# A change to a kernel

A Trainium2 kernel in Tile. Each change is traced through the code before it is run; then its result is given, and at the end why.

## The inputs

From the reference program:

~~~python
D_MODEL = 1024
BATCH = 1
SEQ = 256
DEPTH = 2
MEM_LEN = 256
D_RG = 1024
RG_BLOCKS = 4
RG_BLOCK = D_RG // RG_BLOCKS
RG_C = 8.0
CONV_W = 4
D_ML = 1024
ML_HEADS = 4
ML_HEAD_DIM = D_ML // ML_HEADS
ML_CHUNK = 128
D_XA = 1024
XA_HEADS = 4
XA_HEAD_DIM = D_XA // XA_HEADS
N_BRANCH = 3
N_IN = 2 * D_RG + 2 * D_ML + 2 * ML_HEADS + D_XA + N_BRANCH * D_MODEL
D_FF = 3584
N_EXPERTS = 8
TOP_K = 2
MOE_BLOCK = 128
N_DENSE = (DEPTH + 1) // 2
N_MOE = DEPTH // 2
EPS = 1e-6
GRID_W = 64
CTX_LEN = 256
HEAD_DIM = 64
ROPE_BASE = 10000.0
NORM_EPS = 1e-6
NEG_INF = -1e30
Q_BLOCK = 128
DIFF_HEADS = 4
DIFF_WIDTH = DIFF_HEADS * 2 * HEAD_DIM
NA_HEADS = 8
NA_WIDTH = NA_HEADS * HEAD_DIM
NA_MAX_ROWS = 8
NA_COLS = 16
AB_Q_COLS = DIFF_WIDTH + NA_WIDTH
AB_IN = 3 * DIFF_WIDTH + 3 * NA_WIDTH
AB_OUT = DIFF_WIDTH + NA_WIDTH
GQA_HEADS = 16
GQA_KV_HEADS = 4
GQA_GROUP = GQA_HEADS // GQA_KV_HEADS
SWA_WINDOW = 128
C_Q_COLS = GQA_HEADS * HEAD_DIM
C_KV_COLS = GQA_KV_HEADS * HEAD_DIM
def setup_inputs(seed=0):
    out = dict(first_inputs(seed))
    for name, value in second_inputs(seed + 1).items():
        if name != "x":
            out[name + "_2"] = value
    return out
def setup_inputs(seed=0):
    import zlib
    import numpy as np
    out = dict(_drawn_inputs(seed))
    spreads = {}
    factors = {'rg_b_a': 8.0,
     'rg_b_x': 4.862,
     'ml_b_i': 64.0,
     'mem_norm_g': 7.4,
     'norm_g_2': 8.0,
     'diff_lambda_2': 8.0,
     'diff_sub_g_2': 8.0,
     'na_rpb_2': 8.0,
     'attn_sinks_2': 8.0,
     'final_g_2': 32.132}
    for name, (base, spread) in spreads.items():
        noise = np.random.default_rng([zlib.crc32(name.encode()), seed]).standard_normal(out[name].shape)
        drawn = base * np.exp(spread * noise) if base else spread * noise
        out[name] = jnp.asarray(drawn.astype(out[name].dtype))
    for name, factor in factors.items():
        out[name] = (out[name] * factor).astype(out[name].dtype)
    return out
~~~

## The kernel

This version passes the check below. Parts that the changes do not touch are left out, as marked.

~~~python
import math
from contextlib import ExitStack
import numpy as np
import concourse.bass as bass
from concourse import mybir
F32 = mybir.dt.float32
F32R = mybir.dt.float32r
I32 = mybir.dt.int32
U32 = mybir.dt.uint32
AF = mybir.ActivationFunctionType
OP = mybir.AluOpType
AX = mybir.AxisListType
D = 1024
S = 256
KT = 8
EPS = 1e-6
NEG = -1e30
# ... lines 18 to 23 stand in the diff
        "norm_g_2", "diff_sub_g_2", "final_g_2"]
DIRECT = ["w_in", "rg_w_a", "rg_w_x", "ml_w_q", "ml_w_k", "ml_w_v", "ml_b_i", "ml_b_f", "w_kv", "w_br_rg",
          "w_br_ml", "w_br_xa", "w_out", "ffn_w1", "ffn_w3", "ffn_w2", "router_w", "router_b", "moe_w1",
          "moe_w3", "moe_w2", "c_2", "c_ctx_2", "w_in_ab_2", "w_out_ab_2", "diff_lambda_2", "na_rpb_2", "w_in_c_2",
          "w_out_c_2", "attn_sinks_2", "ffn_w1_2", "ffn_w3_2", "ffn_w2_2"]
def constants():
    p = np.arange(128)
    parts = {}
    parts["ident"] = np.eye(128)
# ... lines 33 to 40 left out
    late = {}
    first, parts = parts, late
    parts["slots"] = np.broadcast_to(np.arange(256), (128, 256))
# ... lines 44 to 67 left out
    at, tables = {}, []
    for group in (first, late):
# ... lines 70 to 73 left out
        tables.append(np.ascontiguousarray(np.concatenate(list(group.values()), axis=1).astype(np.float32)))
    return at, tables
class Kernel:
    def __init__(self, tc, A, shapes, out, const_at, stop=None):
        self.tc, self.nc, self.A, self.out, self.const_at, self.stop = tc, tc.nc, A, out, const_at, stop
# ... lines 79 to 83 left out
    def vec(self, name, *idx):
        off, shape = self.vec_at[name]
        lead = shape[:-1]
        per = shape[-1] // 128
        flat = 0
        for i, n in enumerate(lead):
            flat = flat * n + (idx[i] if i < len(idx) else 0)
        return self.vecs[:, off + flat * per: off + (flat + 1) * per]
    def const(self, name):
        off, n = self.const_at[name]
        return self.consts[:, off:off + n]
    def load(self, src, nk, n, k0=0, c0=0):
        raw = self.rawp.tile([128, 2048], F32, name="raw")
        v = raw[:, :nk * n].rearrange("p (k n) -> p k n", k=nk)
        self.nc.sync.dma_start(v, src[k0 * 128:(k0 + nk) * 128, c0:c0 + n].rearrange("(k p) n -> p k n", p=128))
        return v
    def split(self, view, a, b):
        nc = self.nc
        hi = self.hip.tile([128, a, b], F32R, name="hi", tag="hi")
        lo = self.lop.tile([128, a, b], F32R, name="lo", tag="lo")
        nc.scalar.copy(hi, view)
        nc.vector.tensor_sub(lo, view, hi.bitcast(F32))
        return hi, lo
    def bank(self, tag="a"):
        return self.psum.tile([128, 2, 256], F32, name="ps_" + tag, tag=tag)
    def big(self, name, dt=F32):
        return self.actp.tile([128, KT, S], dt, name=name, tag="big")
    def act_pair(self, name):
        return self.big(name + "h", F32R), self.big(name + "l", F32R)
    def proj(self, out, w, x, nk=KT, start=True, stop=True, skip=False):
# ... lines 114 to 116 left out
        for k in range(nk):
            for b in (xh, xl):
                nc.tensor.matmul(out, wh[:, k, :], b[:, k, :], start=start and n == 0, stop=False,
                                 skip_group_check=skip)
                n += 1
        for k in range(nk):
            nc.tensor.matmul(out, wl[:, k, :], xh[:, k, :], start=False, stop=stop and k == nk - 1,
                             skip_group_check=skip)
    def proj2(self, src, c0, x, tag="a"):
        ps = self.bank(tag)
        raw = self.load(src, KT, 256, c0=c0)
        for f in range(2):
            w = self.split(raw[:, :, f * 128:(f + 1) * 128], KT, 128)
            self.proj(ps[:, f, :], w, x)
        return ps
# ... lines 132 to 138 stand in the diff
        nc.vector.tensor_scalar(t[0].bitcast(I32), v.bitcast(I32), 1, None, op0=OP.arith_shift_right)
        nc.vector.tensor_scalar(t[0].bitcast(I32), t[0].bitcast(I32), -1, 0x5f3759df, op0=OP.mult, op1=OP.add)
        for _ in range(steps):
            nc.vector.tensor_mul(t[1], t[0], t[0])
            nc.vector.scalar_tensor_tensor(t[1], t[1], -0.5, v, op0=OP.mult, op1=OP.mult)
            nc.vector.scalar_tensor_tensor(t[0], t[1], 1.5, t[0], op0=OP.add, op1=OP.mult)
        return t[0]
    def spread(self, cols):
        nc = self.nc
        ps = self.bank("b")
        for t in range(2):
            dg = self.work.tile([128, 128], F32, name="diag", bufs=2)
            nc.vector.tensor_scalar(dg, self.ident, cols[:, t:t + 1], None, op0=OP.mult)
# ... lines 152 to 157 stand in the diff
            sq = self.pair("sq")
            nc.scalar.activation(sq, x[:, 2 * j:2 * j + 2, :], AF.Square)
            for i in range(2):
                for t in range(2):
                    nc.tensor.matmul(ps[:, 0, t:t + 1], sq[:, i, t * 128:(t + 1) * 128], self.ones[:, 0:1],
# ... lines 163 to 169 stand in the diff
        rstd = self.rms(x)
        rb = rstd[:, None, :].to_broadcast([128, 2, S])
        for j in range(4):
            xg = self.pair("xg")
            for i in range(2):
                f = 2 * j + i
                nc.vector.tensor_scalar(xg[:, i, :], x[:, f, :], g[:, f:f + 1], None, op0=OP.mult)
            nc.vector.tensor_mul(xg, xg, rb)
            s2 = slice(2 * j, 2 * j + 2)
            if shift is None:
                nc.scalar.copy(hi[:, s2, :], xg)
                nc.vector.tensor_sub(lo[:, s2, :], xg, hi[:, s2, :].bitcast(F32))
            else:
                for i in range(2):
                    f = 2 * j + i
                    nc.scalar.activation(hi[:, f, :], xg[:, i, :], AF.Identity, bias=shift[:, f:f + 1])
                    nc.vector.scalar_tensor_tensor(lo[:, f, :], xg[:, i, :], shift[:, f:f + 1],
                                                   hi[:, f, :].bitcast(F32), op0=OP.add, op1=OP.subtract)
        return hi, lo
    def log1p_exp_neg(self, out2, u, shape):
        nc = self.nc
        t = [self.row()[0:shape[0], 0:shape[1]] for i in range(3)]
        nc.vector.tensor_scalar(t[0], u, 2.0, None, op0=OP.add)
# ... lines 193 to 196 left out
        for k in (15, 13, 11, 9, 7, 5, 3):
            nc.vector.scalar_tensor_tensor(t[2], t[2], 1.0 / k, t[1], op0=OP.add, op1=OP.mult)
        nc.vector.scalar_tensor_tensor(out2, t[2], 1.0, t[0], op0=OP.add, op1=OP.mult)
    def setup(self):
        nc, A = self.nc, self.A
        self.vecs = self.persist.tile([128, self.n_vec], F32, name="vecs")
        self.consts = self.persist.tile([128, A["consts"].shape[1]], F32, name="consts")
        self.x = self.persist.tile([128, KT, S], F32, name="x")
# ... lines 205 to 207 left out
        self.ident, self.ones, self.eps = self.const("ident"), self.const("ones"), self.const("eps")
# ... lines 209 to 213 left out
    def tables(self):
# ... lines 215 to 226 left out
        nc.scalar.activation(t[0], t[0], AF.Exp, scale=-1.0)
        self.log1p_exp_neg(t[1], t[0], [128, 16])
        nc.vector.tensor_scalar(t[0], lam, -1.0, 0.0, op0=OP.mult, op1=OP.max)
        nc.vector.scalar_tensor_tensor(t[2], t[1], 2.0, t[0], op0=OP.mult, op1=OP.add)
# ... lines 231 to 234 left out
    def conv(self, pad, w, b, g, out):
        nc = self.nc
        for i in range(2):
            f = 2 * g + i
            nc.vector.tensor_scalar(out[:, i, :], pad[:, i, 3:3 + S], w(3)[:, f:f + 1], b[:, f:f + 1],
                                    op0=OP.mult, op1=OP.add)
            for k in range(3):
                nc.vector.scalar_tensor_tensor(out[:, i, :], pad[:, i, k:k + S], w(k)[:, f:f + 1], out[:, i, :],
                                               op0=OP.mult, op1=OP.add)
    def padded(self, ps):
        pad = self.b1.tile([128, 2, S + 4], F32, name="pad", bufs=2)
        self.nc.gpsimd.memset(pad[:, :, 0:3], 0.0)
        self.nc.scalar.copy(pad[:, :, 3:3 + S], ps)
        return pad
    def block_w(self, names, l, g):
        ts = []
        for n in names:
            t = self.b1.tile([128, 2, 256], F32, name="bd", bufs=4)
            self.nc.sync.dma_start(t, self.A[n][l, g].rearrange("(k p) n -> p k n", p=128))
            ts.append(t)
# ... lines 255 to 257 left out
        ps = self.bank()
# ... lines 259 to 263 left out
    def gate_rows(self, l, h):
        nc, W = self.nc, self.work
        raw = W.tile([128, KT, 8], F32, name="ifw", bufs=1)
        nc.sync.dma_start(raw, self.A["w_in"][l, :, 4096:4104].rearrange("(k p) n -> p k n", p=128))
        hi = W.tile([128, KT, 8], F32R, name="ifh", bufs=1)
        lo = W.tile([128, KT, 8], F32R, name="ifl", bufs=1)
        nc.scalar.copy(hi, raw)
        nc.vector.tensor_sub(lo, raw, hi.bitcast(F32))
        r = {n: self.row()[0:4, :] for n in ("i", "f", "u", "lp")}
        ps = self.bank("b")
        for j in range(2):
            self.proj(ps[0:4, j, :], (hi[:, :, 4 * j:4 * j + 4], lo[:, :, 4 * j:4 * j + 4]), h)
# ... lines 276 to 278 left out
        nc.scalar.activation(r["u"], r["u"], AF.Exp, scale=-1.0)
        self.log1p_exp_neg(r["lp"], r["u"], [4, S])
        nc.vector.tensor_scalar(r["f"], r["f"], 0.0, None, op0=OP.min)
        nc.vector.scalar_tensor_tensor(r["f"], r["lp"], -2.0, r["f"], op0=OP.mult, op1=OP.add)
        r.update({n: self.row()[0:4, :] for n in ("F", "a")})
        r.update({n: self.b1.tile([128, S], F32, name="row_" + n, bufs=1)[0:4, :] for n in ("M", "em")})
        ones = self.ones[0:4, :]
        nc.vector.tensor_tensor_scan(r["F"], ones, r["f"], 0.0, OP.mult, OP.add)
# ... lines 287 to 289 left out
        nc.vector.tensor_tensor_scan(r["M"], zero, r["a"], 0.0, OP.add, OP.max)
        nc.vector.tensor_add(r["F"], r["F"], r["M"])
        nc.scalar.activation(r["em"], r["F"], AF.Exp, scale=-1.0)
        pt = self.bank("b")
        for j in range(2):
            nc.tensor.transpose(pt[:, 0, 4 * j:4 * j + 4], r["a"][:, j * 128:(j + 1) * 128], self.ident[0:4, 0:4])
# ... lines 296 to 298 left out
    def tok2(self, src, c0, x):
        nc = self.nc
        ps = self.bank()
        raw = self.load(src, KT, 256, c0=c0)
        xh, xl = x
        ws = [self.split(raw[:, 4 * q:4 * q + 4, :], 4, 256) for q in range(2)]
        for t in range(2):
            ts = slice(t * 128, (t + 1) * 128)
# ... lines 307 to 323 left out
        ps = self.bank("b")
# ... lines 325 to 330 left out
        nc.vector.tensor_reduce(mx, ps, axis=AX.X, op=OP.max)
# ... lines 332 to 369 left out
        nc.scalar.activation(th, c, AF.Tanh, scale=0.5)
# ... lines 371 to 393 left out
        ps = self.bank("b")
# ... lines 395 to 451 left out
        py = self.proj2(w_in, 1024 + g * 256, h)
# ... lines 453 to 455 left out
        nc.scalar.activation(y2, y2, AF.Tanh, scale=math.sqrt(2.0 / math.pi) * 0.044715)
        nc.vector.scalar_tensor_tensor(ge, y2, 1.0, py, op0=OP.add, op1=OP.mult)
# ... lines 458 to 481 left out
    def rg_c(self, st, g, y):
        nc = self.nc
        ge, xc, tr, a = st[g]
        nc.scalar.activation(tr, tr, AF.Sqrt, scale=-1.0)
# ... lines 486 to 488 left out
        for j in range(2):
            nc.vector.tensor_tensor_scan(hs[:, j, :], a[:, j, :], xc[:, j, :], 0.0, OP.mult, OP.add)
        nc.vector.scalar_tensor_tensor(hs, hs, 0.25, ge, op0=OP.mult, op1=OP.mult)
        s2 = slice(2 * g, 2 * g + 2)
        nc.scalar.copy(y[0][:, s2, :], hs)
        nc.vector.tensor_sub(y[1][:, s2, :], hs, y[0][:, s2, :].bitcast(F32))
    def gate(self, st, l, b, h, j):
# ... lines 496 to 499 left out
        for q in range(2):
            f = l * 24 + b * 8 + 2 * j + q
            nc.scalar.activation(t[:, q, :], pg[:, q, :], AF.Tanh, scale=0.5, bias=hb[:, f:f + 1])
        st[j] = t
    def merge(self, st, l, b, y, merged, j):
# ... lines 505 to 507 left out
        s2 = slice(2 * j, 2 * j + 2)
        if b == 2:
            nc.vector.scalar_tensor_tensor(merged[:, s2, :], t, 1.0, pp, op0=OP.add, op1=OP.mult)
        else:
            nc.vector.scalar_tensor_tensor(t, t, 1.0, pp, op0=OP.add, op1=OP.mult)
            nc.vector.tensor_add(merged[:, s2, :], merged[:, s2, :], t)
    def memory(self, l):
        m = self.big("mem")
        self.nc.sync.dma_start(m, self.A["mem_t"].rearrange("(k p) t -> p k t", p=128))
        return self.norm(m, self.vec("mem_norm_g", l), "mn")
    def mixer(self, l, mn):
        nc = self.nc
        h = self.norm(self.x, self.vec("norm_mix_g", l), "h")
# ... lines 521 to 533 left out
        merged = self.big("merged")
        rows = self.bank("b")
        self.gate(G, l, 2, h, 0)
        self.xa_c(X, 3, yx)
        for g in range(4):
            if g < 3:
                self.ml_a(M, l, h, g + 1)
                self.gate(G, l, 2, h, g + 1)
# ... lines 542 to 549 left out
        for g in range(4):
            self.gate(G, l, 1, h, g)
# ... lines 552 to 559 left out
        for g in range(4):
            self.gate(G, l, 0, h, g)
# ... lines 562 to 565 left out
        for j in range(4):
            s2 = slice(2 * j, 2 * j + 2)
            nc.scalar.activation(m[0][:, s2, :], merged[:, s2, :], AF.Copy, scale=0.5)
            nc.vector.scalar_tensor_tensor(m[1][:, s2, :], merged[:, s2, :], 0.5, m[0][:, s2, :].bitcast(F32),
                                           op0=OP.mult, op1=OP.subtract)
        for j in range(4):
            self.add_x(0, j, self.proj2(self.A["w_out"][l], 256 * j, m))
    def ffn(self, hs, w1, w3, w2, ff, add, ada=0):
        nc, W = self.nc, self.work
# ... lines 575 to 578 left out
        def up(u):
            r1, r3 = self.load(w1, KT, 256, c0=u * 256), self.load(w3, KT, 256, c0=u * 256)
            ps = [(self.bank(), self.bank()) for _ in hs]
            for q, r in ((0, r1), (1, r3)):
                for f in range(2):
                    w = self.split(r[:, :, f * 128:(f + 1) * 128], KT, 128)
# ... lines 585 to 587 left out
            for s in range(len(hs)):
                p1, p3 = ps[s]
                t = self.pair("gt")
                nc.scalar.activation(t, p1, AF.Tanh, scale=0.5)
                nc.vector.scalar_tensor_tensor(t, t, 1.0, p1, op0=OP.add, op1=OP.mult)
                nc.vector.scalar_tensor_tensor(t, t, 0.5, p3, op0=OP.mult, op1=OP.mult)
                gh, gl = self.pair("gh", F32R), self.pair("gl", F32R)
                nc.scalar.copy(gh, t)
                nc.vector.tensor_sub(gl, t, gh.bitcast(F32))
                gs[u].append((gh, gl))
        def down(u):
            nonlocal accs
            r2 = self.load(w2, 2, D, k0=2 * u)
            ws = [self.split(r2[:, k:k + 1, :], 1, D) for k in range(2)]
            for s in range(len(hs)):
# ... lines 603 to 607 left out
                for k in range(2):
                    wh, wl = ws[k]
                    for f in range(8):
                        o = accs[f // 2][:, f % 2, :]
                        st = fresh and k == 0 and f % 2 == 0
                        fs = slice(f * 128, (f + 1) * 128)
                        nc.tensor.matmul(o, wh[:, 0, fs], gh[:, k, :], start=st, stop=False, skip_group_check=True)
                        nc.tensor.matmul(o, wh[:, 0, fs], gl[:, k, :], start=False, stop=False, skip_group_check=True)
                        nc.tensor.matmul(o, wl[:, 0, fs], gh[:, k, :], start=False, stop=(end and k == 1),
                                         skip_group_check=True)
                if end:
                    for j in range(4):
                        add(s, j, accs[j])
        for u in range(n + 1):
            if u < n:
                up(u)
            if u:
                down(u - 1)
            self.ada(ada)
# ... lines 627 to 652 stand in the diff
                nc.vector.tensor_scalar(one[i][:, t, :], lg[:, t, :], top[:, t, i:i + 1], None, op0=OP.is_equal)
                nc.vector.tensor_tensor_scan(cum[:, t, :], self.ones[:, 0:NE], one[i][:, t, :], 0.0, OP.mult, OP.add)
            nc.vector.scalar_tensor_tensor(one[i], cum, 1.0, one[i], op0=OP.is_equal, op1=OP.mult)
            if i == 0:
                nc.vector.tensor_scalar(cum, one[0], -1.0, 1.0, op0=OP.mult, op1=OP.add)
                nc.vector.tensor_mul(lg, lg, cum)
                nc.vector.scalar_tensor_tensor(lg, one[0], -3e38, lg, op0=OP.mult, op1=OP.add)
        ex = self.moep.tile([128, 2, 2], F32, name="ex", bufs=1)
        nc.vector.tensor_sub(ex[:, :, 1], top[:, :, 1], top[:, :, 0])
        nc.scalar.activation(ex[:, :, 1], ex[:, :, 1], AF.Exp)
        nc.vector.tensor_scalar(ex[:, :, 0], ex[:, :, 1], 1.0, None, op0=OP.add)
        nc.vector.reciprocal(ex[:, :, 0], ex[:, :, 0])
        nc.vector.tensor_mul(ex[:, :, 1], ex[:, :, 1], ex[:, :, 0])
        nc.vector.tensor_add(mask, one[0], one[1])
        for t in range(2):
            nc.vector.tensor_scalar(gate[:, t, :], one[0][:, t, :], ex[:, t, 0:1], None, op0=OP.mult)
            nc.vector.scalar_tensor_tensor(gate[:, t, :], one[1][:, t, :], ex[:, t, 1:2], gate[:, t, :],
                                           op0=OP.mult, op1=OP.add)
        pp = self.bank("b")
        nc.tensor.matmul(pp[:, 0, 0:NE], self.const("before"), mask[:, 0, :], start=True, stop=True)
        nc.tensor.matmul(pp[:, 0, NE:2 * NE], self.const("before"), mask[:, 1, :], start=False, stop=False,
                         skip_group_check=True)
        nc.tensor.matmul(pp[:, 0, NE:2 * NE], self.ones[:, :128], mask[:, 0, :], start=False, stop=True,
                         skip_group_check=True)
        nc.vector.tensor_copy(pos, pp[:, 0, 0:2 * NE].rearrange("p (t e) -> p t e", t=2))
        for t in range(2):
            nc.tensor.matmul(pp[:, 1, 0:NE], self.ones[:, :128], mask[:, t, :], start=False, stop=(t == 1),
                             skip_group_check=True)
        count = self.moep.tile([128, NE + 1], I32, name="count", bufs=1)
# ... lines 682 to 704 stand in the diff
        for t in range(2):
            for j in range(2):
                e = e0 + j
                nc.vector.tensor_scalar(oh[:, t, j * 128:(j + 1) * 128], self.slots[:, base:base + 128],
                                        pos[:, t, e:e + 1], mask[:, t, e:e + 1], op0=OP.is_equal, op1=OP.mult)
        xg = self.act_pair("xg")
        for q in range(4):
            ps = self.bank("b")
            for i in range(2):
                f = slice((2 * q + i) * 128, (2 * q + i + 1) * 128)
                for t in range(2):
                    for p in range(2):
                        nc.tensor.matmul(ps[:, i, :], ht[p][:, t, f], oh[:, t, :], start=(t + p == 0),
                                         stop=(t + p == 2))
            s2 = slice(2 * q, 2 * q + 2)
            nc.scalar.copy(xg[0][:, s2, :], ps)
            nc.vector.tensor_sub(xg[1][:, s2, :], ps, xg[0][:, s2, :].bitcast(F32))
        return xg
    def expert(self, e, xg, off, mask, gate, pos, base=0):
        nc, W = self.nc, self.work
        w1, w3, w2 = (self.A[n][0, e] for n in ("moe_w1", "moe_w3", "moe_w2"))
        xs = [x[:, :, off:off + 128] for x in xg]
        flat = lambda p: p.rearrange("p a b -> p (a b)")
        og = self.pair("og")
        for t in range(2):
            nc.vector.tensor_scalar(og[:, t, 0:128], self.slots[:, base:base + 128], pos[:, t, e:e + 1],
                                    gate[:, t, e:e + 1], op0=OP.is_equal, op1=OP.mult)
        pt = self.bank("b")
        for t in range(2):
            nc.tensor.transpose(pt[:, 0, t * 128:(t + 1) * 128], og[:, t, 0:128], self.ident)
        gt = self.moep.tile([128, S], F32, name="sct", bufs=2)
        nc.scalar.copy(gt, pt[:, 0, :])
        ys = [self.bank("b") for _ in range(2)]
        prev = None
        def down(c, g):
            for q in range(2):
                raw = self.load(w2, 2, D, k0=4 * c + 2 * q)
                for k in range(2):
                    wh, wl = self.split(raw[:, k:k + 1, :], 1, D)
                    kk = 2 * q + k
                    for n in range(2):
                        o, ns = flat(ys[n]), slice(n * 512, (n + 1) * 512)
                        nc.tensor.matmul(o, g[0][:, kk, :], wh[:, 0, ns], start=(c + kk == 0), stop=False)
                        nc.tensor.matmul(o, g[1][:, kk, :], wh[:, 0, ns], start=False, stop=False)
                        nc.tensor.matmul(o, g[0][:, kk, :], wl[:, 0, ns], start=False, stop=(c == 6 and kk == 3))
        for c in range(7):
            hs = []
# ... lines 752 to 758 stand in the diff
                            kk = 4 * q + 2 * p + k
                            nc.tensor.matmul(o, xs[0][:, kk, :], wh[:, k, :], start=(kk == 0), stop=False)
                            nc.tensor.matmul(o, xs[1][:, kk, :], wh[:, k, :], start=False, stop=False)
                            nc.tensor.matmul(o, xs[0][:, kk, :], wl[:, k, :], start=False, stop=(kk == 7))
                hs.append(o)
            t = flat(self.pair("mt"))
            nc.scalar.activation(t, hs[0], AF.Tanh, scale=0.5)
            nc.vector.scalar_tensor_tensor(t, t, 1.0, hs[0], op0=OP.add, op1=OP.mult)
            nc.vector.scalar_tensor_tensor(t, t, 0.5, hs[1], op0=OP.mult, op1=OP.mult)
# ... lines 768 to 774 stand in the diff
            if prev is not None:
                down(c - 1, prev)
            prev = g
        down(6, prev)
        y = self.moep.tile([128, D], F32, name="y", bufs=2)
        for n in range(2):
            nc.scalar.copy(y[:, n * 512:(n + 1) * 512], flat(ys[n]))
        for j in range(4):
            ps = self.bank("b")
            for i in range(2):
                f = 2 * j + i
                nc.tensor.matmul(ps[:, i, :], y[:, f * 128:(f + 1) * 128], gt, start=True, stop=True)
# ... lines 787 to 802 stand in the diff
                self.expert(e + j, xg, 128 * j, mask, gate, pos)
    def ada_setup(self):
        nc = self.nc
        self.silu = {}
        for n in ("c_2", "c_ctx_2"):
            c = self.A[n]
            t = self.adap.tile([128, D], F32, name="silu_" + n, bufs=1)
            nc.sync.dma_start(t, bass.AP(tensor=c.tensor, offset=c.offset, ap=[[0, 128], [1, D]]))
            for i in range(2):
                v = t[:, 512 * i:512 * i + 512]
                u = self.adap.tile([128, 512], F32, name="prod", bufs=2)
                nc.scalar.activation(u, v, AF.Tanh, scale=0.5)
                nc.vector.scalar_tensor_tensor(v, u, 1.0, v, op0=OP.add, op1=OP.mult)
# ... lines 816 to 819 left out
        self.mod_part = {k: self.persist.tile([128, 2, 48], F32, name="modp_%s%d" % k) for k in keys}
        self.later = LATER
        self.ada_left = [(l, c) for l in range(2) for c in range(48)]
    def ada(self, n=1):
        nc = self.nc
        for _ in range(n):
            if not self.ada_left:
                break
# ... lines 828 to 834 stand in the diff
                            continue
                        pr = self.adap.tile([128, 512], F32, name="prod", bufs=2)
                        nc.gpsimd.tensor_mul(pr, raw, s[:, 512 * q:512 * q + 512])
                        nc.scalar.activation(pr, pr, AF.Copy, accum_out=self.mod_part[name, l][:, q, c:c + 1])
    def ada_end(self):
        nc = self.nc
        for (name, l), m in self.mod.items():
            n = 16 if name == "c_ctx_2" and l == 1 else 48
            p = self.mod_part[name, l]
            nc.vector.tensor_add(m[:, :n], p[:, 0, :n], p[:, 1, :n])
            nc.vector.tensor_add(m[:, :n], m[:, :n], self.vec("ada_b_2", l)[:, :n])
    def mods(self, s, l, j):
        return self.mod["c_ctx_2" if s == 0 else "c_2", l][:, 8 * j:8 * j + 8]
    def modulated(self, s, l, i, name):
        g = self.sec.tile([128, 8], F32, name="gmod", bufs=4)
        self.nc.vector.scalar_tensor_tensor(g, self.mods(s, l, 3 * i + 1), 1.0, self.vec("norm_g_2", l, i),
                                            op0=OP.add, op1=OP.mult)
        return self.norm(self.streams[s], g, name, shift=self.mods(s, l, 3 * i))
    def add_mod(self, s, l, i, j, ps):
        m, x = self.mods(s, l, 3 * i + 2), self.streams[s]
        for q in range(2):
            f = 2 * j + q
            self.nc.vector.scalar_tensor_tensor(x[:, f, :], ps[:, q, :], m[:, f:f + 1], x[:, f, :], op0=OP.mult,
                                                op1=OP.add)
    def multi(self, src, c0, xs):
        pss = [self.bank() for _ in xs]
        raw = self.load(src, KT, 256, c0=c0)
        for f in range(2):
            w = self.split(raw[:, :, f * 128:(f + 1) * 128], KT, 128)
# ... lines 864 to 866 left out
    def multi_tok(self, src, c0, xs):
        nc = self.nc
        raw = self.load(src, KT, 256, c0=c0)
        ws = [self.split(raw[:, 4 * q:4 * q + 4, :], 4, 256) for q in range(2)]
        out = []
        for xh, xl in xs:
            ps = self.bank()
            for t in range(2):
                ts = slice(t * 128, (t + 1) * 128)
                for k in range(KT):
# ... lines 877 to 879 left out
                    nc.tensor.matmul(ps[:, t, :], xh[:, k, ts], wl[:, k % 4, :], start=False, stop=(k == KT - 1))
            out.append(ps)
# ... lines 882 to 884 left out
    def rope(self, ps):
        nc = self.nc
        t, m = self.half_pair("rt"), self.half_pair("rp")
        nc.scalar.copy(t, ps)
        pr = self.bank("b")[:, 0, :]
        nc.tensor.matmul(pr, self.late["rot"], t, start=True, stop=True)
        nc.vector.tensor_mul(m, pr, self.late["sin"])
        nc.vector.tensor_mul(t, t, self.late["cos"])
        nc.vector.tensor_add(t, t, m)
        return t
    def half_pair(self, name):
        return self.sec.tile([128, S], F32, name=name, tag="half", bufs=3)
    def q_stack(self, src, out):
        nc = self.nc
        for b in range(2):
            a, o = slice(64 * b, 64 * b + 64), slice(64 - 64 * b, 128 - 64 * b)
            nc.scalar.copy(out[a, b, :], src[a, :])
            nc.vector.tensor_sub(out[o, b, :], src[a, :], out[a, b, :].bitcast(F32))
    def k_stack(self, src, out):
        nc = self.nc
        for b in range(2):
            a, o = slice(64 * b, 64 * b + 64), slice(64 - 64 * b, 128 - 64 * b)
            nc.scalar.copy(out[a, 0, b, :], src[a, :])
            nc.scalar.copy(out[o, 0, b, :], src[a, :])
            nc.vector.tensor_sub(out[a, 1, b, :], src[a, :], out[a, 0, b, :].bitcast(F32))
            nc.vector.tensor_sub(out[o, 1, b, :], src[a, :], out[a, 0, b, :].bitcast(F32))
    def v_stack(self, ps):
# ... lines 912 to 914 left out
        nc.scalar.copy(v[:, :, :, 0, :], src)
        nc.vector.tensor_sub(v[:, :, :, 1, :], src, v[:, :, :, 0, :].bitcast(F32))
        return v
    def score(self, out, q, b, t, k, first):
        for part in range(2):
            self.nc.tensor.matmul(out, q[:, b, t * 128:(t + 1) * 128], k[:, part, b, :], start=first and part == 0,
                                  stop=part == 1, skip_group_check=True)
    def attend(self, q, b, ks, vs, hv, put, more=None, sink=None):
# ... lines 923 to 925 left out
        def weigh():
# ... lines 927 to 950 left out
            for t in range(2):
                nc.scalar.activation(dst[t], srcs[t], AF.Exp, scale=0.125, bias=mx[:, t:t + 1],
# ... lines 953 to 959 left out
        def turn():
            st["pT"] = []
            for n in range(nk):
                pt = self.bank("b")
                for t in range(2):
                    for kk in range(2):
                        src = st["p"][t]
                        src = src[:, kk * 128:(kk + 1) * 128] if nk == 1 else src[:, n, kk * 128:(kk + 1) * 128]
                        nc.tensor.transpose(pt[:, kk, t * 128:(t + 1) * 128], src, self.ident)
                hi, lo = self.pair("pTh", F32R), self.pair("pTl", F32R)
                nc.scalar.copy(hi, pt)
                nc.vector.tensor_sub(lo, pt, hi.bitcast(F32))
                st["pT"].append((hi, lo))
        def gather():
            put(hv, lambda out, first: product(out, first))
        def product(out, first):
            n = 0
            for (hi, lo), v in zip(st["pT"], vs):
                for kk in range(2):
                    w = v[:, kk, hv].rearrange("p a d -> p (a d)")
                    for x in (hi, lo):
                        n += 1
                        nc.tensor.matmul(out, w, x[:, kk, :], start=first and n == 1, stop=n == 4 * nk,
                                         skip_group_check=True)
# ... lines 984 to 1001 left out
    def diff(self, s, q, ks, vs, f, dst):
# ... lines 1003 to 1005 left out
        def job(t):
# ... lines 1007 to 1041 left out
            def gather():
                if t == 0:
                    both["po"] = self.bank()
                po = both["po"]
                for kt in range(2 * nk):
                    nc.tensor.matmul(po[:, 0, t * 128:(t + 1) * 128], st["pT"][:, kt * 128:(kt + 1) * 128],
                                     vs[kt // 2][:, kt % 2, f * 128:(f + 1) * 128], start=(t + kt == 0),
                                     stop=(kt == 2 * nk - 1), skip_group_check=True)
                if t == 0:
                    return
                o, ss = self.half_pair("ot"), self.own("ss", 2)
                for i in range(2):
                    c = slice(i * 128, (i + 1) * 128)
                    nc.scalar.activation(o[:, c], po[:, 0, c], AF.Square, accum_out=ss[:, i:i + 1])
                nc.vector.tensor_scalar(ss, ss, 1.0 / 128, EPS, op0=OP.mult, op1=OP.add)
                r = self.rsqrt(ss, [128, 2])
                for i in range(2):
                    c = slice(i * 128, (i + 1) * 128)
                    nc.vector.tensor_scalar(o[:, c], po[:, 0, c], r[:, i:i + 1], None, op0=OP.mult)
                both["o"] = o
# ... lines 1062 to 1072 left out
        queue, live = [], []
# ... lines 1074 to 1094 left out
    def split_act(self, x, name):
        nc = self.nc
        hi, lo = self.act_pair(name)
# ... lines 1098 to 1117 left out
    def second_setup(self):
        nc, A = self.nc, self.A
        skip = self.const_at["slots"][1]
        tab = self.sec.tile([128, A["late"].shape[1] - skip], F32, name="late", bufs=1)
        nc.sync.dma_start(tab, A["late"][:, skip:])
        self.late = {n: tab[:, self.const_at[n][0] - skip:self.const_at[n][0] - skip + self.const_at[n][1]]
                     for n in ("cos", "sin", "rot", "flip", "namask", "swa")}
# ... lines 1125 to 1128 left out
        lt = self.sec.tile([128, 4, 64], F32, name="lam4", bufs=1)
# ... lines 1130 to 1147 left out
    def mixer_ab(self):
        nc, A = self.nc, self.A
# ... lines 1150 to 1153 left out
        def dense(kind, u, f):
            q0, k0, v0 = (256 * u + (0, 512)[kind], 256 * u + (1024, 2048)[kind], 256 * u + (1536, 2560)[kind])
# ... lines 1156 to 1179 left out
            def values():
                vals[kind, u] = []
                for ps in self.multi_tok(w, v0, hs):
                    if kind == 0:
                        v = self.att.tile([128, 2, 256], F32, name="vd", tag="vs", bufs=3)
                        nc.scalar.copy(v, ps)
                    else:
                        v = self.v_stack(ps)
                    vals[kind, u].append(v)
            for s in range(2):
                steps.append(lambda s=s: keys(s))
            for s in range(2):
                steps.append(lambda s=s: queries(s))
            if f == 0:
                steps.append(values)
            return steps
        def jobs(kind, u, f):
# ... lines 1197 to 1200 left out
            for s in range(2):
# ... lines 1202 to 1207 left out
                for b in range(2):
                    def more(ps, t, b=b):
                        nc.tensor.matmul(ps[:, 1, :], self.late["flip"], bias[:, t, b].rearrange("p i c -> p (i c)"),
                                         start=False, stop=True, skip_group_check=True)
                    out.append(self.attend(Q[g][s], b, ks, vs, 2 * f + b, put, more if s else None))
# ... lines 1213 to 1219 left out
    def mixer_c(self):
        nc, A = self.nc, self.A
        hs = [self.modulated(s, 1, 0, f"h{s}") for s in range(2)]
        w = A["w_in_c_2"][0]
        oT = self.big("o")
        swa = self.late["swa"].rearrange("p (a b) -> p a b", a=2)
        K, V, Q, raws = {}, [], {}, {}
        def keys(P, s):
            if s == 0:
                if P == 0:
                    raws["k"] = self.load(w, KT, 256, c0=1024)
                raws["kw"] = self.split(raws["k"][:, :, P * 128:(P + 1) * 128], KT, 128)
# ... lines 1232 to 1234 left out
            k = self.att.tile([128, 2, 2, S], F32R, name="ks", tag="ks", bufs=4)
            self.k_stack(self.rope(ps) if s else ps, k)
            K[P].append(k)
        def values():
            V.extend(self.v_stack(ps) for ps in self.multi_tok(w, 1280, hs))
        def queries(P, g):
            if g == 0:
                raws["q"] = [self.load(w, KT, 256, c0=512 * P + 256 * i) for i in range(2)]
            hi = self.hip.tile([128, KT, 128], F32R, name="hi", tag="hi")
            lo = self.lop.tile([128, KT, 128], F32R, name="lo", tag="lo")
            for i in range(2):
                src = raws["q"][i][:, :, 64 * g:64 * g + 64]
                c = slice(64 * i, 64 * i + 64)
                nc.scalar.copy(hi[:, :, c], src)
                nc.vector.tensor_sub(lo[:, :, c], src, hi[:, :, c].bitcast(F32))
            ps = self.bank()[:, 0, :]
            self.proj(ps, (hi, lo), hs[1])
            q = self.att.tile([128, 2, S], F32R, name="qc", tag="qc", bufs=8)
            self.q_stack(self.rope(ps), q)
            Q[P, g] = q
        def more(ps, t):
            c = slice(128 * (1 - t), 128 * (2 - t))
            nc.tensor.matmul(ps[:, 1, c], self.ident, swa[:, t, :], start=False, stop=True, skip_group_check=True)
        def jobs(P):
            out = []
            for i in range(2):
                for g in range(4):
# ... lines 1262 to 1265 left out
                    out.append(self.attend(Q[P, g], i, K[P], V, 2 * P + i, put, more, sink))
            return out
        step = lambda fn, *a: lambda: fn(*a)
        first = [step(keys, 0, s) for s in range(2)] + [step(queries, 0, g) for g in range(4)] + [values]
        second = [step(keys, 1, s) for s in range(2)] + [step(queries, 1, g) for g in range(4)]
        self.weave([(first, lambda: jobs(0)), (second, lambda: jobs(1))])
# ... lines 1272 to 1274 left out
    def second(self):
        tc, A = self.tc, self.A
        with ExitStack() as c1:
            self.sec = c1.enter_context(tc.tile_pool(name="sec", bufs=2))
            self.rawp = c1.enter_context(tc.tile_pool(name="rawp2", bufs=3))
            self.actp = c1.enter_context(tc.tile_pool(name="actp2", bufs=6))
            self.second_setup()
            with tc.tile_pool(name="att0", bufs=4) as self.att:
# ... lines 1283 to 1290 left out
            with tc.tile_pool(name="att1", bufs=4) as self.att:
# ... lines 1292 to 1303 left out
    def run(self):
        tc, A = self.tc, self.A
        with ExitStack() as ctx:
            pool = lambda name, bufs, **kw: ctx.enter_context(tc.tile_pool(name=name, bufs=bufs, **kw))
            self.persist = pool("persist", 1)
            self.hip = pool("hip", 4)
            self.lop = pool("lop", 4)
            self.work = pool("work", 2)
            self.psum = ctx.enter_context(tc.tile_pool(name="psum", bufs=4, space=bass.MemoryType.PSUM))
            self.phases()
            self.nc.sync.dma_start(self.out.rearrange("(k p) t -> p k t", p=128), self.x)
    def phases(self):
        self.setup()
        self.first()
# ... lines 1318 to 1329 stand in the diff
        self.renorm(self.vec("final_norm_g"))
        if self.stop == "b2x":
            return
        self.second()
        if not self.stop:
            self.renorm(self.vec("final_g_2"))
    def first(self):
        tc, A = self.tc, self.A
        with ExitStack() as c1:
            self.rawp = c1.enter_context(tc.tile_pool(name="rawp", bufs=4))
            self.actp = c1.enter_context(tc.tile_pool(name="actp", bufs=7))
            self.b1 = c1.enter_context(tc.tile_pool(name="b1", bufs=2))
            self.adap = c1.enter_context(tc.tile_pool(name="adap", bufs=2))
            self.tables()
            self.ada_setup()
            for l in range(2):
# ... lines 1346 to 1348 left out
                if l == 0:
                    h = self.norm(self.x, self.vec("norm_ffn_g", 0), "h")
# ... lines 1351 to 1355 left out
def arrays_of(inputs):
# ... lines 1357 to 1363 left out
    const_at, (arrays["consts"], arrays["late"]) = constants()
    return arrays, const_at
def build(nc, arrays, shapes, const_at, stop=None):
    import concourse.tile as tile
    A = {n: nc.dram_tensor(f"in_{n}_dram", a.shape, mybir.dt.from_np(a.dtype), kind="ExternalInput").ap()
         for n, a in arrays.items()}
    out = nc.dram_tensor("out_0_dram", (D, S), F32, kind="ExternalOutput").ap()
    with tile.TileContext(nc, schedule_with_timeline_sim=True) as tc:
        Kernel(tc, A, shapes, out, const_at, stop).run()
def kernel(**inputs):
# ... lines 1374 to 1376 left out
    arrays, const_at = arrays_of(inputs)
    build(nc, arrays, {n: np.asarray(inputs[n]).shape for n in VECS}, const_at)
    r = run_bass_kernel_spmd(nc, [{f"in_{n}_dram": a for n, a in arrays.items()}], core_ids=[0])
    return np.ascontiguousarray(r.results[0]["out_0_dram"].T)[None]
~~~

## The check

Each version is built for the chip and then run in the instruction-level simulator with its race detector on. The run must end, and the outputs must be finite and agree with the reference within bounds. A version can fail by a data race, a semaphore race, a deadlock, NaN or inf, wrong values, a read of memory that it has not written, or a refusal by the build. The simulator fills memory that was never written with NaN and refuses most reads of bytes that still belong to an earlier tile. Tile gives a tile its slot at its first write; tiles of one tag take their slots in the order in which the code first writes them, while other ready work may be reordered; a deadlock over slots is found when the kernel is built.

## Change 1, to the kernel above

~~~diff
--- before.py
+++ after.py
@@ -18,6 +18,7 @@
 D_FF = 3584
 HID = 2816
 NE = 8
+AHEAD = 6
 LATER = 100
 VECS = ["norm_mix_g", "conv_rg_w", "conv_rg_b", "rg_b_a", "rg_b_x", "rg_lambda", "conv_ml_w", "conv_ml_b",
         "ml_norm_g", "mem_norm_g", "b_merge", "norm_ffn_g", "final_norm_g", "ada_b_2",
@@ -132,7 +133,7 @@
     def row(self):
         return self.b1.tile([128, S], F32, name="r1", bufs=7)
     def pair(self, name, dt=F32):
-        return self.work.tile([128, 2, S], dt, name=name, tag="w2", bufs=12)
+        return self.work.tile([128, 2, S], dt, name=name, tag="w2", bufs=11)
     def rsqrt(self, v, shape, steps=3):
         nc = self.nc
         t = [self.work.tile([128, 8], F32, name=f"rq{i}", bufs=2)[0:shape[0], 0:shape[1]] for i in range(2)]
@@ -152,6 +153,8 @@
             nc.tensor.matmul(ps[:, 0, t * 128:(t + 1) * 128], self.ones[:, :128], dg, start=True, stop=True)
         return ps
     def rms(self, x):
+        return self.spread(self.rms_cols(x))[:, 0, :]
+    def rms_cols(self, x):
         nc = self.nc
         ps = self.bank("b")
         for j in range(4):
@@ -163,7 +166,7 @@
                                      start=(j + i + t == 0), stop=(j + i == 4), skip_group_check=True)
         ms = self.work.tile([128, 2], F32, name="ms", bufs=2)
         nc.vector.tensor_scalar(ms, ps[:, 0, 0:2], 1.0 / D, EPS, op0=OP.mult, op1=OP.add)
-        return self.spread(self.rsqrt(ms, [128, 2]))[:, 0, :]
+        return self.rsqrt(ms, [128, 2])
     def norm(self, x, g, name, shift=None):
         nc = self.nc
         hi, lo = self.act_pair(name)
@@ -627,26 +630,23 @@
     def add_x(self, s, j, ps):
         s2 = slice(2 * j, 2 * j + 2)
         self.nc.vector.tensor_add(self.x[:, s2, :], self.x[:, s2, :], ps)
-    def route(self, h):
+    def route(self, xg, r):
         nc, W = self.nc, self.work
-        rw = self.moep.tile([128, KT, NE], F32, name="rw", bufs=1)
-        nc.sync.dma_start(rw, self.A["router_w"][0].rearrange("(k p) e -> p k e", p=128))
-        rb = self.moep.tile([128, NE], F32, name="rb", bufs=1)
-        b = self.A["router_b"]
-        nc.sync.dma_start(rb, bass.AP(tensor=b.tensor, offset=b.offset, ap=[[0, 128], [1, NE]]))
+        rw, rb = self.rw, self.rb
         ps = self.bank("b")
-        for t in range(2):
-            for k in range(KT):
-                for i in range(2):
-                    nc.tensor.matmul(ps[:, 0, t * NE:(t + 1) * NE],
-                                     h[i][:, k, t * 128:(t + 1) * 128].bitcast(F32), rw[:, k, :],
-                                     start=(t + k + i == 0), stop=(k == KT - 1 and i == 1), skip_group_check=True)
+        for k in range(KT):
+            nc.tensor.matmul(ps[0:NE, 0, :], rw[:, k, :], xg[:, k, :], start=(k == 0), stop=(k == KT - 1))
+        lt = self.moep.tile([NE, S], F32, name="lt", bufs=1)
+        nc.scalar.copy(lt, ps[0:NE, 0, :])
+        for t in range(2):
+            nc.tensor.transpose(ps[:, 1, t * NE:(t + 1) * NE], lt[:, t * 128:(t + 1) * 128], self.ident[0:NE, 0:NE])
         small = lambda n: self.moep.tile([128, 2, NE], F32, name=n, bufs=1)
         lg, cum, mask, gate, pos = (small(n) for n in ("lg", "cum", "mask", "gate", "pos"))
         one = [small(f"one{i}") for i in range(2)]
         top = self.moep.tile([128, 2, 2], F32, name="top", bufs=1)
-        nc.vector.tensor_add(lg, ps[:, 0, 0:2 * NE].rearrange("p (t e) -> p t e", t=2),
-                             rb[:, None, :].to_broadcast([128, 2, NE]))
+        for t in range(2):
+            nc.vector.scalar_tensor_tensor(lg[:, t, :], ps[:, 1, t * NE:(t + 1) * NE], r[:, t:t + 1], rb,
+                                           op0=OP.mult, op1=OP.add)
         for i in range(2):
             for t in range(2):
                 nc.vector.tensor_reduce(top[:, t, i:i + 1], lg[:, t, :], axis=AX.X, op=OP.max)
@@ -682,23 +682,20 @@
         nc.vector.tensor_copy(count[:, 0:NE], pp[:, 1, 0:NE])
         nc.vector.tensor_reduce(count[:, NE:NE + 1], pp[:, 1, 0:NE], axis=AX.X, op=OP.max)
         return mask, gate, pos, count
-    def by_token(self, h):
-        nc = self.nc
-        out = []
-        for i in range(2):
-            o = self.actp.tile([128, 2, D], F32R, name=f"ht{i}", tag="big")
-            for t in range(2):
-                for q in range(2):
-                    ps = self.bank("b").rearrange("p a b -> p (a b)")
-                    for f in range(4):
-                        nc.tensor.transpose(ps[:, f * 128:(f + 1) * 128],
-                                            h[i][:, 4 * q + f, t * 128:(t + 1) * 128].bitcast(F32), self.ident)
-                    if i == 0:
-                        nc.scalar.copy(o[:, t, q * 512:(q + 1) * 512], ps)
-                    else:
-                        nc.vector.tensor_copy(o[:, t, q * 512:(q + 1) * 512], ps)
-            out.append(o)
-        return out
+    def by_token(self, xg, r):
+        nc = self.nc
+        hi, lo = (self.actp.tile([128, 2, D], F32R, name=f"ht{i}", tag="big") for i in range(2))
+        for t in range(2):
+            for q in range(2):
+                ps = self.bank("b").rearrange("p a b -> p (a b)")
+                for f in range(4):
+                    nc.tensor.transpose(ps[:, f * 128:(f + 1) * 128], xg[:, 4 * q + f, t * 128:(t + 1) * 128],
+                                        self.ident)
+                c = slice(q * 512, (q + 1) * 512)
+                nc.scalar.activation(hi[:, t, c], ps, AF.Copy, scale=r[:, t:t + 1])
+                nc.vector.scalar_tensor_tensor(lo[:, t, c], ps, r[:, t:t + 1], hi[:, t, c].bitcast(F32), op0=OP.mult,
+                                               op1=OP.subtract)
+        return hi, lo
     def gather(self, ht, mask, pos, e0, base=0):
         nc = self.nc
         oh = self.pair("oh", F32R)
@@ -752,7 +749,7 @@
             for w in (w1, w3):
                 o = flat(self.bank())
                 for q in range(2):
-                    raw = self.load(w, 4, 512, k0=4 * q, c0=512 * c)
+                    raw = self.ready.pop(0) if self.ready else self.load(w, 4, 512, k0=4 * q, c0=512 * c)
                     for p in range(2):
                         wh, wl = self.split(raw[:, 2 * p:2 * p + 2, :], 2, 512)
                         for k in range(2):
@@ -768,7 +765,7 @@
             pt = flat(self.bank("b"))
             for j in range(4):
                 nc.tensor.transpose(pt[:, j * 128:(j + 1) * 128], t[:, j * 128:(j + 1) * 128], self.ident)
-            g = [self.work.tile([128, 4, 128], F32R, name=n, tag="w2", bufs=12) for n in ("mgh", "mgl")]
+            g = [self.work.tile([128, 4, 128], F32R, name=n, tag="w2", bufs=11) for n in ("mgh", "mgl")]
             pv = pt.rearrange("p (a b) -> p a b", a=4)
             nc.scalar.copy(g[0], pv)
             nc.vector.tensor_sub(g[1], pv, g[0].bitcast(F32))
@@ -787,16 +784,37 @@
             self.add_x(0, j, ps)
     def moe(self):
         nc, tc = self.nc, self.tc
-        h = self.norm(self.x, self.vec("norm_ffn_g", 1), "h")
-        mask, gate, pos, count = self.route(h)
-        ht = self.by_token(h)
+        self.rw = self.moep.tile([128, KT, NE], F32, name="rw", bufs=1)
+        nc.sync.dma_start(self.rw, self.A["router_w"][0].rearrange("(k p) e -> p k e", p=128))
+        self.rb = self.moep.tile([128, NE], F32, name="rb", bufs=1)
+        b = self.A["router_b"]
+        nc.sync.dma_start(self.rb, bass.AP(tensor=b.tensor, offset=b.offset, ap=[[0, 128], [1, NE]]))
+        self.slots = self.moep.tile([128, 256], F32, name="slots", bufs=1)
+        o, n = self.const_at["slots"]
+        nc.sync.dma_start(self.slots, self.A["late"][:, o:o + n])
+        self.ready = []
+        for c in range(2):
+            for n in ("moe_w1", "moe_w3"):
+                for q in range(2):
+                    if len(self.ready) < AHEAD:
+                        self.ready.append(self.load(self.A[n][0, 0], 4, 512, k0=4 * q, c0=512 * c))
+        xg = self.big("xg")
+        g = self.vec("norm_ffn_g", 1)
+        for f in range(8):
+            nc.vector.tensor_scalar(xg[:, f, :], self.x[:, f, :], g[:, f:f + 1], None, op0=OP.mult)
+        r = self.rms_cols(self.x)
+        mask, gate, pos, count = self.route(xg, r)
+        ht = self.by_token(xg, r)
         most = nc.values_load(count[0:1, NE:NE + 1], min_val=0, max_val=S)
+        rawp, ready, self.ready = self.rawp, self.ready, []
         with tc.If(most > 128):
+            self.rawp = self.rawo
             for e in range(NE):
                 n = nc.values_load(count[0:1, e:e + 1], min_val=0, max_val=S)
                 with tc.If(n > 128):
                     xg = self.gather(ht, mask, pos, e - e % 2, 128)
                     self.expert(e, xg, 128 * (e % 2), mask, gate, pos, 128)
+        self.rawp, self.ready = rawp, ready
         for e in range(0, NE, 2):
             xg = self.gather(ht, mask, pos, e)
             for j in range(2):
@@ -828,7 +846,7 @@
             l, c = self.ada_left.pop(0)
             with self.tc.high_priority(offset=-self.later):
                 for q in range(2):
-                    raw = self.adap.tile([128, 512], F32, name="adaw", bufs=2)
+                    raw = self.adap.tile([128, 512], F32, name="adaw", bufs=3)
                     nc.sync.dma_start(raw, self.A["ada_t"][l, 128 * c:128 * c + 128, 512 * q:512 * q + 512])
                     for name, s in self.silu.items():
                         if name == "c_ctx_2" and l == 1 and c >= 16:
@@ -1318,12 +1336,10 @@
         if self.stop in ("mix0", "ffn0", "mix1"):
             return
         with ExitStack() as c1:
-            self.rawp = c1.enter_context(self.tc.tile_pool(name="rawp1", bufs=8))
+            self.rawp = c1.enter_context(self.tc.tile_pool(name="rawp1", bufs=7))
+            self.rawo = c1.enter_context(self.tc.tile_pool(name="rawo", bufs=2))
             self.actp = c1.enter_context(self.tc.tile_pool(name="actp1", bufs=6))
             self.moep = c1.enter_context(self.tc.tile_pool(name="moep", bufs=2))
-            self.slots = self.moep.tile([128, 256], F32, name="slots", bufs=1)
-            o, n = self.const_at["slots"]
-            self.nc.sync.dma_start(self.slots, self.A["late"][:, o:o + n])
             self.moe()
         if self.stop == "ffn1":
             return
~~~

### Trace

1. Hunks in order.
- `AHEAD = 6` is a new module name.
- Tag `w2` in `work` goes from 12 to 11 slots of 2 KiB, in `pair` and in the `mgh`/`mgl` tiles.
- `rms` is split: `rms_cols` returns the [128, 2] rsqrt, and `rms` spreads it.
- `route` takes an unnormalised F32 `xg` and `r`. It computes logits transposed into PSUM partitions 0:8, adds the tile `lt` [8, 256], and transposes back.
- `by_token` transposes `xg` and scales while it evacuates.
- `expert` pops preloaded raws.
- `moe` loads `rw`, `rb`, `slots` and six raws, builds `xg`, and swaps `rawp` for `rawo` inside the `If`.
- `adaw` goes from 2 to 3 slots, `rawp1` from 8 to 7, and pool `rawo` with 2 is new.

2. Does `rms` still give `norm` the same thing? `self.spread(self.rms_cols(x))[:, 0, :]` composes exactly the old body. The columns come from `sq[:, i, t*128:...]` as stationary against `ones[:, 0:1]`. So column t, partition p is token 128t+p. That orientation matters in steps 5 and 6.

3. Is `r` alive through both users? It is a view of `rq0`, with 2 slots. Between `r = self.rms_cols(self.x)` and the last `r[:, t:t + 1]` in `by_token`, `moe`, `route` and `by_token` call neither `rsqrt` nor `norm`. Nothing takes its slot.

4. Route shapes: `ps[0:NE, 0, :]` is 8 by 256, from `rw[:, k, :]` [128, 8] stationary and `xg[:, k, :]` [128, 256] moving, both F32. Trips k=0 (start), k=4 (accumulate) and k=7 (stop) form one group over columns 0:256 of one 2 KiB bank. No other group opens before stop.

The copy into `lt` reads partitions 0:8 of that half. The two transposes read `lt`, so they follow that copy. They write `ps[:, 1, 0:8]` and `ps[:, 1, 8:16]` on 128 partitions, with `ident[0:8, 0:8]` matching the 8 input partitions.

Could the second transpose's cleared bits harm the first result? The Trainium skill's PSUM page says that `first_mm` clears bits and not data, and nothing accumulates there afterwards. Both results stand.

5. Logits: `scalar_tensor_tensor(lg[:, t, :], ps[...], r[:, t:t+1], rb, mult, add)`. Only one tensor input is in PSUM; the scalar and `rb` are in SBUF at partition 0. The value is (x·g·w)·r + b. The old one was ((x·g·r)·w) + b. Since r depends on the token only, it factors out of the sum over k. After the transpose the partition is the token, so r's column t is the right one. The old form summed the hi and lo parts as F32; the new one multiplies F32 `xg` directly, so precision does not drop by design.

Everything that later uses `lg`, `pos`, `mask` and `count` is unchanged.

6. `by_token`: for t=0, q=0, four transposes put features 0..511 of tokens 0..127 into one bank of 512 fp32. For t=1, q=1 the features are 512..1023 of tokens 128..255. `hi` takes `ps * r` by `AF.Copy` with a per-partition scale. The ScalarE page allows scale as a [128,1] pointer, so the operand kind is legal there. `hi` is F32R and rounded on write; `lo` is `ps*r - hi`, again with one PSUM tensor.

Do ScalarE and VectorE read the same bank at once? The VectorE instruction reads `hi`, which the activation writes, so it follows it. `gather` then sums hi and lo as before. The values match the old `ht` up to rounding.

7. Preloads: the loop gives c=0 w1 q0, w1 q1, w3 q0, w3 q1, then c=1 w1 q0, w1 q1, and stops at 6. `expert` for e=0 pops in the order c, then (w1, w3), then q. At c=0 it pops four. `prev` is None, so no `down` load intervenes. At c=1 w1 pops the last two, and w3 q0 is the first ordinary load. The arguments `4, 512, k0=4*q, c0=512*c` agree, and `A[n][0, 0]` is expert 0.

Could the overflow path steal them? `rawp, ready, self.ready = self.rawp, self.ready, []` empties the list before the `If`, and `self.rawp, self.ready = rawp, ready` restores it after. The first expert outside is e=0, j=0, which matches.

8. Slots for raws: six of seven `rawp1` slots are held across the `If`. Inside, `self.rawp = self.rawo`, so loads of `w1`, `w3` and `w2` take `rawo`'s two slots. Each raw is read only by its own `split` calls right after, so with two slots every load waits on earlier splits only. After the `If`, the seventh slot and those freed by c=0's splits serve w3 of c=1 and `down(0)`. No wait points forward.

9. `big` with six slots: `xg` 1, `ht` 2, then a gathered pair 2, making 5 before `xg` dies. The next pair needs the sixth and the slot of `xg`, which ended at the transposes. No cycle.

10. `w2` with 11. In `ffn` with two streams, `gs[u-1]` holds 4 and `up(u)` writes at most 6 more before `down(u-1)` frees the old ones: 10. In `expert` there are `og`, the previous `mgh`/`mgl`, the current `mt`, `mgh`, `mgl`, and a neighbouring `oh`: 7. Both fit in 11. The jobs of `weave` and several mixer tiles lie in left-out lines, so their peak cannot be counted; the printed lines show no excess.

11. Space in the first phase: `adaw` adds 2 KiB and `w2` gives back 2 KiB, net zero. In the MoE phase `rawp1` loses 8 KiB, `rawo` adds 16, `lt` 1, and `w2` gives back 2: net +7 KiB. The visible sum is hip 16, lop 16, w2 22, raws 72, big 48, moep about 13, x 8, that is about 195 KiB. Smaller persistent and work tiles add roughly 10, against about 208 usable. The widths of `consts` and some tiles are left out, so the total cannot be closed. It looks close but under.

12. First reads of new names: `self.rw`, `self.rb` and `self.slots` are each written by DMA in `moe` before `route` and `gather`. `self.ready` is set before any `expert`, and `self.rawo` is made in `phases` before `moe`. `xg` is written for f = 0..7 before `route`. The third `adaw` slot alters depth only.

13. Weighing: algebra, order, liveness and operands hold in the printed lines. The leftover risks are SBUF space in the MoE phase and a hidden `w2` peak in the weaves. The riskiest new access is the pop of raws held across the `If`; it is closed by `self.rawp, self.ready = rawp, ready` together with the separate `rawo`. The forecast is a pass.

Verdict before the run: it passes the check (chance of passing: 80 in 100).

### Result

The version passed the check.

## Why change 1 passed

A near version deadlocked:

~~~text
DeadlockException: Deadlock detected!
Tile raw_22200 (needed by I-22201, InstDMACopy from kernel.py::99) is waiting for a slot of tag 'raw' (without tag= or offset=, a tile's tag is its name) of pool 'rawp1' (bufs=7); all of that tag's slots are held by raw_12821, raw_12823, raw_12825, raw_12827, raw_12829, raw_12831, raw_22178.
Tile xgh_13059 (needed by I-13038, BassTileConditionalBlock from kernel.py::811) is waiting for a slot of tag 'big' of pool 'actp1' (bufs=6); only 4 of that tag's slots are held (by ht0_12943, ht1_12944, xgh_12978, xgl_12979), but this control-flow block can't start until as many are free as its body uses.
[cut]
~~~

From that version to this one:

~~~diff
--- before.py
+++ after.py
@@ -806,5 +806,4 @@
         mask, gate, pos, count = self.route(xg, r)
         ht = self.by_token(xg, r)
-        first = self.gather(ht, mask, pos, 0)
         most = nc.values_load(count[0:1, NE:NE + 1], min_val=0, max_val=S)
         rawp, ready, self.ready = self.rawp, self.ready, []
@@ -818,5 +817,5 @@
         self.rawp, self.ready = rawp, ready
         for e in range(0, NE, 2):
-            xg = self.gather(ht, mask, pos, e) if e else first
+            xg = self.gather(ht, mask, pos, e)
             for j in range(2):
                 self.expert(e + j, xg, 128 * j, mask, gate, pos)
~~~

The tightest place is the block `with tc.If(most > 128):`, whose body contains `self.gather(...)` and so takes `big` tiles from a pool of six. The message points to the rule: such a block cannot start until enough slots of the tag are free for its body.

The near version ran `first = self.gather(ht, mask, pos, 0)` ahead of the block. `ht0_12943`, `ht1_12944`, `xgh_12978` and `xgl_12979` then held four slots. Two were free, and the block I-13038 still waited, so its body needs more than two. The gathered pair is freed only by experts 0 and 1, which stand after the block.

The raw wait is the other half, likely following from the first. Six ids in steps of two, raw_12821 to raw_12831, match the six preloads in number. With raw_22178 they fill `rawp1`, and their readers are likewise the experts after the block.

Here `xg = self.gather(ht, mask, pos, e)` runs after the block. The F32 `xg` ends with the transposes in `by_token`, so only the two `ht` tiles stay held and four slots are free. The pass shows that four suffice. The six raws are still held across the block, but its own loads use `self.rawp = self.rawo`, so they do not need those slots.

The trace in hindsight. The forecast was right. Step 8 was decisive for the raws: six of seven held, with `rawo` serving the block. Step 9 reached "No cycle" by counting ordinary tile lifetimes; it never tested what the block needs free before it starts, and that is where the near version failed. So the main slot risk was closed only in part.

The recounts agree: 10 and 7 for `w2`, net +7 KiB and a visible sum of 195 KiB. Steps 10 and 11 rested on left-out lines. The pass settles for the build both open doubts of step 13, the space and the `w2` peak. It settles nothing about timing or the chip.

To carry over. When work is moved or preloaded across a Tile conditional block, count for each tag the slots held at its start by tiles whose last readers come after it, and compare the rest with what the block needs free before it starts.
